# A change to a kernel

A Trainium2 kernel in Tile for eight cores. Each change is traced through the code before it is run; then its result is given, and at the end why.

## The inputs

From the reference program:

~~~python
D_MODEL = 1024
BATCH = 1
SEQ = 512
DEPTH = 1
N_MIXERS = 2
EPS = 1e-6
POOL_WINDOWS = (2, 4, 8, 16)
POOL_GROUPS = 4
POOL_GC = D_MODEL // POOL_GROUPS
MLSTM_HEADS = 8
MLSTM_DV = D_MODEL // MLSTM_HEADS
MLSTM_DQK = MLSTM_DV // 2
QK_W = MLSTM_HEADS * MLSTM_DQK
V_W = MLSTM_HEADS * MLSTM_DV
IN_W = 2 * QK_W + 2 * V_W + 2 * MLSTM_HEADS
CONV_K = 4
CHUNK = 64
N_GROUPS = 4
EXPERTS_PER_GROUP = 4
N_EXPERTS = N_GROUPS * EXPERTS_PER_GROUP
TOP_K = 2
D_FF_EXPERT = D_MODEL // 2
N_POOL = (DEPTH + N_MIXERS - 1) // N_MIXERS
N_MLSTM = DEPTH // N_MIXERS
kernel_name = "hybrid_pool_mlstm_hmoe"
_drawn_inputs = setup_float32
def setup_float32(seed: int = 0) -> dict:
    key = jax.random.key(0)
    ks = jax.random.split(key, 20)
    D = D_MODEL
    f32 = jnp.float32
    nrm = lambda k, shape, s: jax.random.normal(k, shape, f32) * s
    b_f = (jnp.tile(jnp.linspace(3.0, 6.0, MLSTM_HEADS, dtype=f32)[None], (N_MLSTM, 1))
           + nrm(ks[8], (N_MLSTM, MLSTM_HEADS), 0.1))
    return {
        "x": nrm(ks[0], (BATCH, SEQ, D), 1.0),
        "mix_norm": 1.0 + nrm(ks[1], (DEPTH, D), 0.02),
        "pool_w": nrm(ks[2], (N_POOL, POOL_GROUPS, POOL_GC, POOL_GC), POOL_GC ** -0.5),
        "pool_scale": 1.0 + nrm(ks[3], (N_POOL, D), 0.02),
        "w_in": nrm(ks[4], (N_MLSTM, D, IN_W), D ** -0.5),
        "conv_w": nrm(ks[5], (N_MLSTM, CONV_K, 2 * QK_W), CONV_K ** -0.5),
        "conv_b": nrm(ks[6], (N_MLSTM, 2 * QK_W), 0.01),
        "gate_bias_i": nrm(ks[7], (N_MLSTM, MLSTM_HEADS), 0.01),
        "gate_bias_f": b_f,
        "head_norm": 1.0 + nrm(ks[9], (N_MLSTM, V_W), 0.02),
        "w_out": nrm(ks[10], (N_MLSTM, V_W, D), V_W ** -0.5),
        "ffn_norm": 1.0 + nrm(ks[11], (DEPTH, D), 0.02),
        "w_group_router": nrm(ks[12], (DEPTH, D, N_GROUPS), D ** -0.5),
        "b_group_router": nrm(ks[13], (DEPTH, N_GROUPS), 0.01),
        "w_expert_router": nrm(ks[14], (DEPTH, D, N_EXPERTS), D ** -0.5),
        "b_expert_router": nrm(ks[15], (DEPTH, N_EXPERTS), 0.01),
        "w_gate": nrm(ks[16], (DEPTH, N_EXPERTS, D, D_FF_EXPERT), D ** -0.5),
        "w_up": nrm(ks[17], (DEPTH, N_EXPERTS, D, D_FF_EXPERT), D ** -0.5),
        "w_down": nrm(ks[18], (DEPTH, N_EXPERTS, D_FF_EXPERT, D), D_FF_EXPERT ** -0.5),
        "final_norm": 1.0 + nrm(ks[19], (D,), 0.02),
    }
def setup_float32(seed=0):
    import zlib
    import numpy as np
    out = dict(_drawn_inputs(seed))
    spreads = {}
    factors = {'b_group_router': 7.232,
     'b_expert_router': 19.464,
     'final_norm': 8.014,
     'pool_scale': 3.102,
     'ffn_norm': 3.166}
    for name, (base, spread) in spreads.items():
        noise = np.random.default_rng([zlib.crc32(name.encode()), seed]).standard_normal(out[name].shape)
        drawn = base * np.exp(spread * noise) if base else spread * noise
        out[name] = __import__('jax').numpy.asarray(drawn.astype(out[name].dtype))
    for name, factor in factors.items():
        out[name] = (out[name] * factor).astype(out[name].dtype)
    return out
def setup_inputs():
    return {k: jnp.asarray(v).astype(jnp.bfloat16) for k, v in setup_float32(0).items()}
~~~

## The kernel

This version passes the check below.

~~~python
import numpy as np
from concourse import bass, mybir
from concourse.libnrt import PhysicalAddress, logical_to_physical_core_id
from concourse.kernels.custom_comms.operand import get_peer_info
ALL = ("core_a", "core_b", "hbm")
BF = mybir.dt.bfloat16
F32 = mybir.dt.float32
ALU = mybir.AluOpType
ACTF = mybir.ActivationFunctionType
AX = mybir.AxisListType
POOL = mybir.EngineType.Pool
G8 = [list(range(8))]
D = 1024
T = 512
WINDOWS = (2, 4, 8, 16)
E = 96
EPS = 1e-6
def input_shard_spec():
    return {
        "w_gate": (None, ALL, None, None),
        "w_up": (None, ALL, None, None),
        "w_down": (None, ALL, None, None),
    }
def _phys(arm, r):
    lg = arm.logical - arm.logical % 8 + r
    p = logical_to_physical_core_id(lg, arm.node_id_4, trn_type="TRN2")
    return PhysicalAddress.from_phys(p % 128, node_id=arm.node_id_4)
def _peer(arm, r):
    return get_peer_info(arm.pa, _phys(arm, r))
def _incs(arm, senders):
    return sum(
        bin(get_peer_info(_phys(arm, r), arm.pa).peer_dma_mask).count("1") for r in senders
    )
def _pool_matrix():
    b = np.zeros((2, 80, 4, 64), np.float32)
    for first in range(2):
        base = 0 if first == 0 else 64
        for gi, w in enumerate(WINDOWS):
            for t in range(64):
                cnt = min(base + t + 1, w)
                for dt in range(w):
                    src = t - dt
                    if src >= 0:
                        b[first, src, gi, t] += 1.0 / cnt
                    elif first == 1:
                        b[first, 80 + src, gi, t] += 1.0 / cnt
                b[first, t, gi, t] -= 1.0
    sel = np.zeros((2, 80, 64), np.float32)
    sel[0, 0:64] = np.eye(64)
    sel[1, 16:80] = np.eye(64)
    b = b.reshape(2, 80, 256)
    b[1] = np.concatenate([b[1, 64:80], b[1, 0:64]], 0)
    return np.concatenate([b, sel], 2).reshape(2 * 80, 320)
def _consts_bf():
    c = np.zeros((128, 608), np.float32)
    c[:, 0:128] = np.triu(np.ones((128, 128)), 1)
    c[:, 128:256] = 1.0
    c[:, 256:352] = np.arange(1, 97)[None, :]
    c[:, 352:608] = (np.arange(2)[:, None, None] * 16 + np.zeros((1, 8, 1)) + np.arange(16)[None, None, :]).reshape(1, 256)
    return c
def kernel(tc, ins, outs):
    import ml_dtypes
    nc = tc.nc
    out = outs[0][0]
    V, A, P, PE = nc.vector, nc.scalar, nc.gpsimd, nc.tensor
    x = ins["x"][0]
    cbf_d = nc.inline_tensor(_consts_bf().astype(ml_dtypes.bfloat16), name="cbf_d")
    id_d = nc.inline_tensor(np.eye(128).astype(ml_dtypes.bfloat16), name="id_d")
    b_d = nc.inline_tensor(_pool_matrix(), name="b_d")
    pid = nc.sync.partition_id()
    with tc.sbuf_pool(name="sb", bufs=1) as sb, tc.psum_pool(name="ps", bufs=1) as ps, tc.manual_schedule():
        def bank(i, shape, dt, name):
            return ps.tile(shape, dt, name=name, tag=f"b{i}")
        epst = sb.tile([128, 1], F32, name="epst")
        wz = sb.tile([128, 512], BF, name="wz")
        xts = sb.tile([128, 8, 128], BF, name="xts")
        dummy = sb.tile([1, 1], F32, name="dummy")
        V.memset(wz[:], 1.0)
        V.memset(epst[:], EPS)
        V.memset(xts[:, :, 80:128], 0.0)
        vpid = nc.vector.partition_id()
        dmb = [None]
        def warm(n, b=7):
            if not n:
                return
            if dmb[0] is None or dmb[0][0] != b:
                dmb[0] = (b, bank(b, [128, 512], F32, f"dmb{b}"))
            for _ in range(n):
                PE.matmul(dmb[0][1][:], lhsT=wz[:, 0:128], rhs=wz[:], start=True, stop=True)
        ident_t = sb.tile([128, 128], BF, name="ident")
        A.dma_start(ident_t[:], id_d[:, :])
        ident = ident_t[:]
        pw = [sb.tile([128, 4, 256], BF, name=f"pw{h}") for h in range(2)]
        def ld_pw(q, h):
            q.dma_start(pw[h][:], ins["pool_w"][0][2 * h:2 * h + 2].rearrange("g (k p) d -> p (g k) d", p=128))
        ld_pw(A, 0)
        A.activation(dummy[:], epst[0:1, :], ACTF.Sqrt)
        vecs = sb.tile([24, 128], BF, name="vecs")
        wrg = sb.tile([8, 128, 4], BF, name="wrg")
        rb = sb.tile([64, 20], BF, name="rb")
        wr = sb.tile([128, 8, 20], BF, name="wr")
        P.dma_start(wrg[:], ins["w_group_router"][0].rearrange("(k p) e -> k p e", p=128))
        P.dma_start(vecs[0:8, :], ins["ffn_norm"][0].rearrange("(k p) -> k p", p=128))
        P.dma_start(vecs[8:16, :], ins["pool_scale"][0].rearrange("(k p) -> k p", p=128))
        P.dma_start(vecs[16:24, :], ins["mix_norm"][0].rearrange("(k p) -> k p", p=128))
        P.dma_start(rb[:, 0:4], ins["b_group_router"][0:1, :].to_broadcast([64, 4]))
        P.dma_start(rb[:, 4:20], ins["b_expert_router"][0:1, :].to_broadcast([64, 16]))
        notfirst = (pid + 7) // 8
        xt = sb.tile([80, D], BF, name="xt")
        nc.sync.dma_start(xt[:], x[bass.ds((pid * 64 + 433 - notfirst * 16) % 433, 80), :])
        nc.sync.dma_start(wr[:, :, 4:20], ins["w_expert_router"][0].rearrange("(k p) e -> p k e", p=128))
        b_sb = sb.tile([80, 320], F32, name="b_sb")
        nc.sync.dma_start(b_sb[:], b_d[bass.ds(notfirst * 80, 80), :])
        ld_pw(nc.sync, 1)
        scb = sb.tile([128, D], BF, name="scb")
        nc.sync.dma_start(scb[:], ins["pool_scale"][0:1, :].to_broadcast([128, D]))
        cbf = sb.tile([128, 608], BF, name="cbf")
        nc.sync.dma_start(cbf[:], cbf_d[:, :])
        ffnb = sb.tile([64, D], BF, name="ffnb")
        nc.sync.dma_start(ffnb[:], ins["ffn_norm"][0:1, :].to_broadcast([64, D]))
        ustrict = cbf[:, 0:128]
        ones = cbf[:, 128:256]
        iotae = cbf[:, 256:352]
        iotas = cbf[:, 352:608]
        wg_d, wu_d, wd_d = ins["w_gate"][0], ins["w_up"][0], ins["w_down"][0]
        wg = [[sb.tile([128, 4, 512], BF, name=f"wg{e}{h}") for h in range(2)] for e in range(2)]
        wu = [[sb.tile([128, 4, 512], BF, name=f"wu{e}{h}") for h in range(2)] for e in range(2)]
        wd = [[sb.tile([128, 4, 512], BF, name=f"wd{e}{h}") for h in range(2)] for e in range(2)]
        def ldw(t, src):
            nc.sync.dma_start(t[:], src.rearrange("(k p) f -> p k f", p=128))
        def ldh(t, src, h):
            ldw(t[h], src[h * 512:(h + 1) * 512, :])
        ldh(wg[0], wg_d[0], 0)
        ldh(wg[0], wg_d[0], 1)
        ldh(wu[0], wu_d[0], 0)
        ldh(wu[0], wu_d[0], 1)
        ldh(wg[1], wg_d[1], 0)
        PIECES = ((0, 512), (512, 256), (768, 256))
        QUART = ((0, 0), (0, 256), (1, 0), (2, 0))
        xin = [sb.tile([128, 2, 512], BF, name=f"xin{h}") for h in range(2)]
        msk = sb.tile([128, 2, 16], BF, name="msk")
        win = sb.tile([128, 2, 16], BF, name="win")
        yret = [sb.tile([128, 2, n], BF, name=f"yret{o}") for o, n in PIECES]
        fin = [sb.tile([64, 8, 256], BF, name=f"fin{h}") for h in range(4)]
        def rsq(dst, a, b, c):
            if c is not None:
                V.tensor_scalar(b, b, c, None, op0=ALU.add)
            A.activation(dst, a, ACTF.Sqrt, bias=b)
            V.reciprocal(dst, dst)
        warm(6)
        junk = sb.tile([128, 512], BF, name="junk")
        junk2 = sb.tile([128, 512], BF, name="junk2")
        ssx = sb.tile([80, 2], F32, name="ssx")
        rx = sb.tile([80, 1], F32, name="rx")
        bp = sb.tile([80, 320], BF, name="bp")
        bpf = sb.tile([80, 256], F32, name="bpf")
        A.activation(junk[0:80, :], xt[:, 0:512], ACTF.Square, scale=1 / 32, accum_out=ssx[:, 0:1])
        V.scalar_tensor_tensor(junk2[0:80, :], xt[:, 512:1024], 1 / 1024, xt[:, 512:1024],
                               op0=ALU.mult, op1=ALU.mult, accum_out=ssx[:, 1:2])
        V.tensor_scalar(ssx[:, 1:2], ssx[:, 1:2], EPS, None, op0=ALU.add)
        A.activation(rx[:], ssx[:, 0:1], ACTF.Sqrt, bias=ssx[:, 1:2])
        pwt = [sb.tile([128, 4, 256], BF, name=f"pwt{h}") for h in range(2)]
        pwp = [bank(1 + hh, [128, 4, 256], BF, f"pwp{hh}") for hh in range(2)]
        def tr_pw(hh):
            for gd in range(4):
                g2, dd = gd // 2, gd % 2
                for kk in range(2):
                    PE.transpose(pwp[hh][:, gd, kk * 128:(kk + 1) * 128],
                                 pw[hh][:, g2 * 2 + kk, dd * 128:(dd + 1) * 128], ident)
        w1v = sb.tile([128, 2, 8, 20], F32, name="w1v")
        whl = sb.tile([128, 2, 8, 40], BF, name="whl")
        vc = sb.tile([128, 3, 8], F32, name="vc")
        mixc = vc[:, 2, :]
        tr_pw(0)
        vep = bank(3, [128, 3, 8], BF, "vep")
        wrp = bank(6, [128, 4, 8], BF, "wrp")
        PE.transpose(vep[:].rearrange("p a b -> p (a b)"), vecs[:], ident[0:24, 0:24])
        for e in range(4):
            PE.transpose(wrp[:, e, :], wrg[:, :, e], ident[0:8, 0:8])
        xtp = bank(0, [128, 8, 80], BF, "xtp")
        for k in range(8):
            PE.transpose(xtp[:, k, :], xt[:, k * 128:(k + 1) * 128], ident[0:80, 0:80])
        V.tensor_copy(vc[:], vep[:])
        V.tensor_copy(bp[:, 256:320], b_sb[:, 256:320])
        V.tensor_tensor(vc[:, 1, :], vc[:, 1, :], vc[:, 0, :], op=ALU.mult)
        V.tensor_copy(wr[:, :, 0:4], wrp[:].rearrange("p e k -> p k e"))
        V.reciprocal(rx[:], rx[:])
        A.copy(pwt[0][:], pwp[0][:])
        A.copy(xts[:, :, 0:80], xtp[:])
        hps = [bank(4 + h, [64, 512], F32, f"hps{h}") for h in range(2)]
        ssh = sb.tile([64, 2], F32, name="ssh")
        rh = sb.tile([64, 1], F32, name="rh")
        for h in range(2):
            PE.matmul(hps[h][:], lhsT=bp[:, 256:320], rhs=xt[:, h * 512:(h + 1) * 512], start=True, stop=False)
        tr_pw(1)
        A.copy(pwt[1][:], pwp[1][:])
        V.tensor_tensor(w1v[:, 1], wr[:], vc[:, 1, :].unsqueeze(2).to_broadcast([128, 8, 20]), op=ALU.mult)
        V.tensor_scalar(bp[:, 0:256], b_sb[:, 0:256], rx[:], None, op0=ALU.mult)
        V.tensor_copy(whl[:, 1, :, 0:20], w1v[:, 1])
        V.tensor_tensor(w1v[:, 0], wr[:], vc[:, 0, :].unsqueeze(2).to_broadcast([128, 8, 20]), op=ALU.mult)
        V.tensor_tensor(whl[:, 1, :, 20:40], w1v[:, 1], whl[:, 1, :, 0:20], op=ALU.subtract)
        V.tensor_copy(whl[:, 0, :, 0:20], w1v[:, 0])
        A.activation(bpf[:], b_sb[:, 0:256], ACTF.Copy, scale=rx[:])
        pws = [sb.tile([128, 2, 2, 256], BF, name=f"pws{h}") for h in range(2)]
        scb4 = scb[:].rearrange("p (g d) -> p g d", g=4).unsqueeze(2).to_broadcast([128, 4, 2, 256])
        def mk_pws(eng, h):
            eng.tensor_tensor(pws[h][:], pw[h][:].rearrange("p (g k) d -> p g k d", k=2),
                              scb4[:, 2 * h:2 * h + 2], op=ALU.mult)
        mk_pws(P, 0)
        ptp = bank(3, [128, 8, 64], F32, "ptp")
        for k in range(8):
            PE.matmul(ptp[:, k, :], lhsT=xt[:, k * 128:(k + 1) * 128],
                      rhs=bp[:, (k // 2) * 64:(k // 2 + 1) * 64], start=True, stop=True)
        pts = sb.tile([128, 8, 64], BF, name="pts")
        V.tensor_tensor(pts[:], ptp[:], mixc.unsqueeze(2).to_broadcast([128, 8, 64]), op=ALU.mult)
        mk_pws(V, 1)
        V.tensor_tensor(whl[:, 0, :, 20:40], w1v[:, 0], whl[:, 0, :, 0:20], op=ALU.subtract)
        warm(2)
        def mix(h):
            for g2 in range(2):
                for kk in range(2):
                    PE.matmul(hps[h][:, g2 * 256:(g2 + 1) * 256], lhsT=pts[:, (h * 2 + g2) * 2 + kk, :],
                              rhs=pws[h][:, g2, kk, :], start=False, stop=(g2 == 1 and kk == 1))
            A.activation(junk[0:64, :], hps[h][:], ACTF.Square, scale=1 / 32, accum_out=ssh[:, h:h + 1])
        mps = bank(6, [128, 8, 20], F32, "mps")
        for g in range(4):
            for kk in range(2):
                n = 0
                for dd in range(2):
                    for w in range(2):
                        PE.matmul(mps[:, g * 2 + kk, :],
                                  lhsT=pwt[g // 2][:, (g % 2) * 2 + dd, kk * 128:(kk + 1) * 128],
                                  rhs=whl[:, 1, g * 2 + dd, 20 * w:20 * w + 20], start=(n == 0), stop=(n == 3))
                        n += 1
        mix(1)
        mix(0)
        w2 = sb.tile([128, 8, 20], F32, name="w2")
        w2hl = sb.tile([128, 8, 40], BF, name="w2hl")
        V.tensor_tensor(w2[:], mps[:], mixc.unsqueeze(2).to_broadcast([128, 8, 20]), op=ALU.mult)
        V.tensor_copy(w2hl[:, :, 0:20], w2[:])
        V.tensor_tensor(w2hl[:, :, 20:40], w2[:], w2hl[:, :, 0:20], op=ALU.subtract)
        V.tensor_scalar(ssh[:, 1:2], ssh[:, 1:2], EPS, None, op0=ALU.add)
        ups = bank(0, [128, 4, 20], F32, "ups")
        ups4 = bank(1, [128, 20], F32, "ups4")
        for k in range(8):
            for i in range(2):
                PE.matmul(ups[:, k // 2, :], lhsT=xts[:, k, :], rhs=w2hl[:, k, 20 * i:20 * i + 20],
                          start=(k % 2 == 0 and i == 0), stop=(k % 2 == 1 and i == 1))
        for k in range(8):
            for i in range(2):
                PE.matmul(ups4[:], lhsT=xts[:, k, :], rhs=whl[:, 0, k, 20 * i:20 * i + 20],
                          start=(k == 0 and i == 0), stop=(k == 7 and i == 1))
        us = sb.tile([80, 4, 20], F32, name="us")
        us4 = sb.tile([80, 20], F32, name="us4")
        V.tensor_copy(us[:], ups[0:80])
        V.tensor_copy(us4[:], ups4[0:80])
        lps = bank(2, [64, 20], F32, "lps")
        for g in range(4):
            PE.matmul(lps[:], lhsT=bpf[:, g * 64:(g + 1) * 64], rhs=us[:, g, :], start=(g == 0), stop=False)
        PE.matmul(lps[:], lhsT=b_sb[:, 256:320], rhs=us4[:], start=False, stop=True)
        xn = sb.tile([64, D], BF, name="xn")
        hr = sb.tile([64, D], BF, name="hr")
        lg = sb.tile([64, 20], F32, name="lg")
        rsq(rh[:], ssh[:, 0:1], ssh[:, 1:2], None)
        for h in (1, 0):
            sl = slice(h * 512, h * 512 + 512)
            A.activation(hr[:, sl], hps[h][:], ACTF.Copy, scale=rh[:])
            P.tensor_tensor(xn[:, sl], hr[:, sl], ffnb[:, sl], op=ALU.mult)
        A.activation(dummy[:], epst[0:1, :], ACTF.Exp)
        warm(7)
        V.scalar_tensor_tensor(lg[:], lps[:], rh[:], rb[:], op0=ALU.mult, op1=ALU.add)
        ngm = sb.tile([64, 1], F32, name="ngm")
        V.tensor_reduce(ngm[:], lg[:, 0:4], axis=AX.X, op=ALU.max, negate=True)
        gex = sb.tile([64, 4], F32, name="gex")
        gsum = sb.tile([64, 1], F32, name="gsum")
        A.activation(gex[:], lg[:, 0:4], ACTF.Exp, bias=ngm[:], accum_out=gsum[:])
        gneg = sb.tile([64, 4], F32, name="gneg")
        V.tensor_scalar(gneg[:], lg[:, 0:4], ngm[:], 0.0, op0=ALU.add, op1=ALU.is_lt)
        elm = sb.tile([64, 4, 4], F32, name="elm")
        V.scalar_tensor_tensor(elm[:], gneg[:].unsqueeze(2).to_broadcast([64, 4, 4]), -1e30,
                               lg[:, 4:20].rearrange("p (a b) -> p a b", a=4), op0=ALU.mult, op1=ALU.add)
        elf = elm[:].rearrange("p a b -> p (a b)")
        m8 = sb.tile([64, 8], F32, name="m8")
        pmx = sb.tile([64, 8], F32, name="pmx")
        V.tensor_reduce(pmx[:], elm[:].rearrange("p a (c b) -> p (a c) b", b=2), axis=AX.X, op=ALU.max)
        V.max(m8[:], elf)
        mask8 = sb.tile([64, 8], BF, name="mask8")
        V.tensor_scalar(mask8[:], pmx[:], m8[:, 1:2], None, op0=ALU.is_ge)
        pps = bank(0, [64, 8], F32, "pps")
        c8 = sb.tile([64, 8], BF, name="c8")
        V.tensor_scalar(c8[:], pmx[:], m8[:, 1:2], 64.0, op0=ALU.is_lt, op1=ALU.mult)
        PE.matmul(pps[:], lhsT=ustrict[0:64, 0:64], rhs=mask8[:], start=True, stop=False)
        PE.matmul(pps[:], lhsT=ident[0:64, 0:64], rhs=c8[:], start=False, stop=True)
        warm(0)
        nm1 = sb.tile([64, 1], F32, name="nm1")
        V.tensor_scalar(nm1[:], m8[:, 0:1], -1.0, None, op0=ALU.mult)
        sel16 = sb.tile([64, 16], BF, name="sel16")
        V.tensor_scalar(sel16[:], elf, m8[:, 1:2], None, op0=ALU.is_ge)
        eex = sb.tile([64, 16], F32, name="eex")
        A.activation(eex[:], elf, ACTF.Exp, bias=nm1[:])
        pd = sb.tile([64, 2, 8, 16], BF, name="pd")
        V.tensor_tensor(pd[:], iotas[0:64, :].rearrange("p (j s q) -> p j s q", j=2, s=8),
                        pps[:].unsqueeze(1).unsqueeze(3).to_broadcast([64, 2, 8, 16]), op=ALU.is_equal)
        def pdj(j):
            return pd[:, j].rearrange("p s q -> p (s q)")
        def a2a(cc, dst, src, sem):
            return cc.remote_dma_broadcast_einops(
                dst, src, remote_sem=sem, rearrange="R (S p) j c -> S (R p) j c", sizes={"p": 16})
        hf = sb.tile([64, D], BF, name="hf")
        msnd = sb.tile([128, 2, 16], BF, name="msnd")
        wsnd = sb.tile([128, 2, 16], BF, name="wsnd")
        xsnd = [sb.tile([128, 2, 512], BF, name=f"xsnd{h}") for h in range(2)]
        pret = sb.tile([128, 2, 64], BF, name="pret")
        fnb = sb.tile([64, D], BF, name="fnb")
        with tc.collective(replica_groups=G8, shared_outs=[msk[:], win[:], xin[0][:], xin[1][:]], sems=4,
                           stream="disp") as cc:
            sps = [[bank((1, 2, 3, 6)[h * 2 + j], [128, 512], F32, f"sps{h}{j}") for j in range(2)] for h in range(2)]
            def rows(src, name):
                t = bank(0, [128, 2, 16], F32, name)
                for j in range(2):
                    PE.matmul(t[:, j, :], lhsT=pdj(j), rhs=src, start=True, stop=True)
                return t
            def disp(h):
                for j in range(2):
                    PE.matmul(sps[h][j][:], lhsT=pdj(j), rhs=xn[:, h * 512:(h + 1) * 512], start=True, stop=True)
            mps_ = rows(sel16[:], "mrow")
            disp(1)
            A.copy(msnd[:], mps_[:])
            im = a2a(cc, msk[:], msnd[:], cc.sems[0])
            disp(0)
            warm(5)
            A.copy(xsnd[1][:, 0, :], sps[1][0][:])
            V.tensor_copy(xsnd[1][:, 1, :], sps[1][1][:])
            i2 = a2a(cc, xin[1][:], xsnd[1][:], cc.sems[2])
            A.copy(xsnd[0][:, 0, :], sps[0][0][:])
            V.tensor_copy(xsnd[0][:, 1, :], sps[0][1][:])
            i1 = a2a(cc, xin[0][:], xsnd[0][:], cc.sems[1])
            e2 = sb.tile([64, 16], F32, name="e2")
            esum = sb.tile([64, 1], F32, name="esum")
            V.scalar_tensor_tensor(e2[:], elf, m8[:, 1:2], eex[:], op0=ALU.is_ge, op1=ALU.mult, accum_out=esum[:])
            rden = sb.tile([64, 1], F32, name="rden")
            V.tensor_tensor(rden[:], esum[:], gsum[:], op=ALU.mult)
            V.reciprocal(rden[:], rden[:])
            comb = sb.tile([64, 16], BF, name="comb")
            V.tensor_scalar(comb[:], e2[:], rden[:], None, op0=ALU.mult)
            wps = rows(comb[:], "wrow")
            A.copy(wsnd[:], wps[:])
            i0 = a2a(cc, win[:], wsnd[:], cc.sems[3])
            V.tensor_copy(wg[1][1][0:1, 0, 0:1], xsnd[0][0:1, 1, 0:1])
            ldh(wg[1], wg_d[1], 1)
            ldh(wu[1], wu_d[1], 0)
            ldh(wu[1], wu_d[1], 1)
            for e, h in ((0, 0), (0, 1), (1, 0), (1, 1)):
                ldw(wd[e][h], wd_d[e][:, h * 512:(h + 1) * 512])
            nc.sync.dma_start(fnb[:], ins["final_norm"][:].unsqueeze(0).to_broadcast([64, D]))
            for h in range(2):
                A.copy(hf[:, h * 512:(h + 1) * 512], hps[h][:])
            cc.wait_inc(cc.sems[0], im, acquire=[msk[:]])
            cc.wait_inc(cc.sems[2], i2, acquire=[xin[1][:]])
            cc.wait_inc(cc.sems[1], i1, acquire=[xin[0][:]])
            cc.wait_inc(cc.sems[3], i0, acquire=[win[:]])
        for h in range(4):
            P.memset(fin[h][:], 0.0)
        mk = sb.tile([128, 2, 2], BF, name="mk")
        V.tensor_copy(mk[:], msk[:, :, bass.ds(vpid * 2, 2)])
        qps = bank(0, [128, 2, 2], F32, "qps")
        PE.matmul(qps[:, 0, :], lhsT=ustrict, rhs=mk[:, 0, :], start=True, stop=True)
        PE.matmul(qps[:, 1, :], lhsT=ustrict, rhs=mk[:, 1, :], start=True, stop=False)
        PE.matmul(qps[:, 1, :], lhsT=ones, rhs=mk[:, 0, :], start=False, stop=True)
        prp = bank(1, [128, 2, 64], BF, "prp")
        for j in range(2):
            PE.transpose(prp[:, j, :], pdj(j), ident[0:64, 0:64])
        A.copy(pret[:], prp[:])
        warm(5)
        pos = sb.tile([128, 2, 2], BF, name="pos")
        V.scalar_tensor_tensor(pos[:], qps[:], 1.0, mk[:], op0=ALU.add, op1=ALU.mult)
        pg = sb.tile([128, 2, 2, E], BF, name="pg")
        V.tensor_tensor(pg[:], iotae.unsqueeze(1).unsqueeze(1).to_broadcast([128, 2, 2, E]),
                        pos[:].unsqueeze(3).to_broadcast([128, 2, 2, E]), op=ALU.is_equal)
        wmc = sb.tile([128, 2, 2], BF, name="wmc")
        xe = [sb.tile([128, 2, 2, E], BF, name=f"xe{kp}") for kp in range(4)]
        for kp in (2, 3, 0, 1):
            xps = bank(2 + kp, [128, 2, 2 * E], F32, f"xps{kp}")
            for k2 in range(2):
                k = kp * 2 + k2
                for j in range(2):
                    PE.matmul(xps[:, k2, :], lhsT=xin[k // 4][:, j, (k % 4) * 128:(k % 4 + 1) * 128],
                              rhs=pg[:, j].rearrange("p e s -> p (e s)"), start=(j == 0), stop=(j == 1))
            (A.copy if kp % 2 == 0 else V.tensor_copy)(
                xe[kp][:].rearrange("p k e s -> p k (e s)"), xps[:])
        cps = bank(0, [E, 2, 2, 128], BF, "cps")
        for e in range(2):
            for j in range(2):
                PE.transpose(cps[:, e, j, :], pg[:, j, e, :], ident)
        cmb = sb.tile([E, 2, 2, 128], BF, name="cmb")
        A.copy(cmb[:], cps[:])
        act = [[sb.tile([128, 2, E], BF, name=f"act{e}{fp}") for fp in range(2)] for e in range(2)]
        th = sb.tile([128, 2, 4, E], F32, name="th")
        t1 = sb.tile([128, 2, 4, E], F32, name="t1")
        for e in range(2):
            for fp in range(2):
                bb = ((6, 7), (2, 3))[fp] if e == 0 else ((0, 1), (6, 7))[fp]
                hg = bank(bb[0], [128, 2, E], F32, f"hg{e}{fp}")
                hu = bank(bb[1], [128, 2, E], F32, f"hu{e}{fp}")
                for dst, w in ((hg, wg[e]), (hu, wu[e])):
                    for f2 in range(2):
                        ft = fp * 2 + f2
                        for k in (4, 5, 6, 7, 0, 1, 2, 3):
                            PE.matmul(dst[:, f2, :], lhsT=w[k // 4][:, k % 4, ft * 128:(ft + 1) * 128],
                                      rhs=xe[k // 2][:, k % 2, e, :], start=(k == 4), stop=(k == 3))
                if e == 0 and fp == 0:
                    V.tensor_copy(wmc[:], win[:, :, bass.ds(vpid * 2, 2)])
                    wcp = bank(4, [E, 2], F32, "wcp")
                    for e_ in range(2):
                        for j in range(2):
                            PE.matmul(wcp[:, e_:e_ + 1], lhsT=pg[:, j, e_, :], rhs=wmc[:, j, e_:e_ + 1], start=(j == 0), stop=(j == 1))
                    wcol = sb.tile([E, 2], F32, name="wcol")
                    V.tensor_scalar(wcol[:], wcp[:], 0.5, None, op0=ALU.mult)
                fs = slice(fp * 2, fp * 2 + 2)
                A.activation(th[:, e, fs], hg[:], ACTF.Tanh, scale=0.5)
                V.scalar_tensor_tensor(t1[:, e, fs], th[:, e, fs], 1.0, hg[:], op0=ALU.add, op1=ALU.mult)
                V.tensor_tensor(act[e][fp][:], t1[:, e, fs], hu[:], op=ALU.mult)
        A.activation(dummy[:], epst[0:1, :], ACTF.Sqrt)
        ye = [[sb.tile([E, n], BF, name=f"ye{e}{o}") for o, n in PIECES] for e in range(2)]
        ysnd = [sb.tile([128, 2, n], BF, name=f"ysnd{o}") for o, n in PIECES]
        vpp = [None] * 4
        with tc.collective(replica_groups=G8, shared_outs=[t[:] for t in yret], sems=3, stream="ret") as cc:
            ysp = [None] * 3
            def down(e, o, n, b):
                yep = bank(b, [E, n], F32, f"yep{e}{o}")
                for q in range(4):
                    PE.matmul(yep[:], lhsT=act[e][q // 2][:, q % 2, :], rhs=wd[e][o // 512][:, q, o % 512:o % 512 + n],
                              start=(q == 0), stop=(q == 3))
                return yep
            def ev(eng, dst, src, e):
                if eng is A:
                    A.activation(dst, src, ACTF.Copy, scale=wcol[:, e:e + 1])
                else:
                    V.tensor_scalar(dst, src, wcol[:, e:e + 1], None, op0=ALU.mult)
            def comb_rows(e, i, js=(0, 1)):
                for j in js:
                    PE.matmul(ysp[i][j][:], lhsT=cmb[:, e, j, :], rhs=ye[e][i][:], start=(e == 0), stop=(e == 1))
            def send(i):
                V.tensor_copy(ysnd[i][:, 0, :], ysp[i][0][:])
                A.copy(ysnd[i][:, 1, :], ysp[i][1][:])
                return a2a(cc, yret[i][:], ysnd[i][:], cc.sems[i])
            def mk(i, j, b):
                return bank(b, [128, PIECES[i][1]], F32, f"ysp{i}{j}")
            ya = down(0, 0, 512, 4)
            ev(A, ye[0][0][:], ya[:], 0)
            yb = down(0, 512, 512, 5)
            ev(V, ye[0][1][:], yb[:, 0:256], 0)
            ev(V, ye[0][2][:], yb[:, 256:512], 0)
            ysp[0] = [mk(0, 0, 0), mk(0, 1, 1)]
            ysp[1] = [mk(1, 0, 2), mk(1, 1, 3)]
            ya = down(1, 0, 512, 6)
            ev(A, ye[1][0][:], ya[:], 1)
            comb_rows(0, 0)
            comb_rows(0, 1)
            comb_rows(1, 0)
            i0 = send(0)
            yb = down(1, 512, 256, 4)
            ev(V, ye[1][1][:], yb[:], 1)
            ysp[2] = [mk(2, 0, 7), None]
            comb_rows(0, 2, (0,))
            yc = down(1, 768, 256, 5)
            ysp[2][1] = mk(2, 1, 6)
            comb_rows(1, 1)
            ev(A, ye[1][2][:], yc[:], 1)
            comb_rows(0, 2, (1,))
            comb_rows(1, 2)
            i1 = send(1)
            i2 = send(2)
            for q in range(4):
                vpp[q] = bank((0, 1, 5, 3)[q], [64, 256], F32, f"vp{q}")
                PE.matmul(vpp[q][:], lhsT=ident[0:64, 0:64], rhs=hf[:, q * 256:(q + 1) * 256], start=True, stop=False)
            warm(0, b=4)
            cc.wait_inc(cc.sems[0], i0, acquire=[yret[0][:]])
            cc.wait_inc(cc.sems[1], i1, acquire=[yret[1][:]])
            cc.wait_inc(cc.sems[2], i2, acquire=[yret[2][:]])
        ssv = sb.tile([64, 4], F32, name="ssv")
        rv = sb.tile([64, 1], F32, name="rv")
        rva = sb.tile([64, 1], F32, name="rva")
        vf = [sb.tile([64, 256], BF, name=f"vf{q}") for q in range(4)]
        vs = sb.tile([64, 256], F32, name="vs")
        for q, (i, o) in enumerate(QUART):
            for j in range(2):
                PE.matmul(vpp[q][:], lhsT=pret[:, j, :], rhs=yret[i][:, j, o:o + 256], start=False, stop=(j == 1))
        def sq(q):
            A.activation(junk[0:64, 0:256], vpp[q][:], ACTF.Square, scale=1 / 32, accum_out=ssv[:, q:q + 1])
        def vmul(q):
            V.tensor_tensor(vf[q][:], vpp[q][:], fnb[:, q * 256:(q + 1) * 256], op=ALU.mult)
        sq(0)
        V.tensor_copy(vs[:], vpp[1][:])
        V.scalar_tensor_tensor(junk2[0:64, 0:256], vs[:], 1 / 1024, vs[:], op0=ALU.mult, op1=ALU.mult,
                               accum_out=ssv[:, 1:2])
        P.tensor_tensor(vf[1][:], vs[:], fnb[:, 256:512], op=ALU.mult)
        V.tensor_scalar(rva[:], ssv[:, 0:1], ssv[:, 1:2], EPS, op0=ALU.add, op1=ALU.add)
        sq(2)
        V.tensor_tensor(rva[:], rva[:], ssv[:, 2:3], op=ALU.add)
        sq(3)
        A.activation(rv[:], ssv[:, 3:4], ACTF.Sqrt, bias=rva[:])
        vmul(0)
        V.reciprocal(rv[:], rv[:])
        with tc.collective(replica_groups=G8, shared_outs=[f[:] for f in fin], sems=4, stream="fin") as cc:
            def move(hs, first):
                for arm in tc.SwitchCoreId([POOL], n=128):
                    r = arm.logical % 8
                    if r:
                        pr = _peer(arm, 0)
                        for h in hs:
                            cc.remote_dma(fin[h][:, r, :], fin[h][:, 0, :], remote_sem=cc.sems[h], pid=pr.peer_pid,
                                          routing_id=pr.peer_routing_id, dma_engine_mask=pr.peer_dma_mask)
                    else:
                        if first:
                            cc.wait_entry_barrier(synchronizes=[f[:] for f in fin])
                        for h in hs:
                            cc.wait_inc(cc.sems[h], _incs(arm, range(1, 8)), acquire=[fin[h][:]])
            A.activation(fin[1][:, 0, :], vf[1][:], ACTF.Copy, scale=rv[:])
            V.tensor_scalar(fin[0][:, 0, :], vf[0][:], rv[:], None, op0=ALU.mult)
            for q in (2, 3):
                V.scalar_tensor_tensor(fin[q][:, 0, :], vpp[q][:], rv[:], fnb[:, q * 256:(q + 1) * 256],
                                       op0=ALU.mult, op1=ALU.mult)
            move((0, 1, 2, 3), True)
        for h in range(4):
            nc.sync.dma_start(out[:, h * 256:(h + 1) * 256].rearrange("(r p) c -> p r c", r=8), fin[h][:])
~~~

## The check

Each version is built for the chip and then run in the instruction-level simulator with its race detector on. The run must end, and the outputs must be finite and agree with the reference within bounds. A version can fail by a data race, a semaphore race, a deadlock, NaN or inf, wrong values, a read of memory that it has not written, or a refusal by the build. The simulator fills memory that was never written with NaN and refuses most reads of bytes that still belong to an earlier tile. Tile gives a tile its slot at its first write; tiles of one tag take their slots in the order in which the code first writes them, while other ready work may be reordered; a deadlock over slots is found when the kernel is built.

## Change 1, to the kernel above

~~~diff
--- before.py
+++ after.py
@@ -14,13 +14,10 @@
 T = 512
 WINDOWS = (2, 4, 8, 16)
 E = 96
+ROWS = 32
 EPS = 1e-6
 def input_shard_spec():
-    return {
-        "w_gate": (None, ALL, None, None),
-        "w_up": (None, ALL, None, None),
-        "w_down": (None, ALL, None, None),
-    }
+    return {}
 def _phys(arm, r):
     lg = arm.logical - arm.logical % 8 + r
     p = logical_to_physical_core_id(lg, arm.node_id_4, trn_type="TRN2")
@@ -126,15 +123,16 @@
         wg = [[sb.tile([128, 4, 512], BF, name=f"wg{e}{h}") for h in range(2)] for e in range(2)]
         wu = [[sb.tile([128, 4, 512], BF, name=f"wu{e}{h}") for h in range(2)] for e in range(2)]
         wd = [[sb.tile([128, 4, 512], BF, name=f"wd{e}{h}") for h in range(2)] for e in range(2)]
+        e0 = pid * 2
         def ldw(t, src):
             nc.sync.dma_start(t[:], src.rearrange("(k p) f -> p k f", p=128))
         def ldh(t, src, h):
             ldw(t[h], src[h * 512:(h + 1) * 512, :])
-        ldh(wg[0], wg_d[0], 0)
-        ldh(wg[0], wg_d[0], 1)
-        ldh(wu[0], wu_d[0], 0)
-        ldh(wu[0], wu_d[0], 1)
-        ldh(wg[1], wg_d[1], 0)
+        ldh(wg[0], wg_d[bass.ds(e0, 1)][0], 0)
+        ldh(wg[0], wg_d[bass.ds(e0, 1)][0], 1)
+        ldh(wu[0], wu_d[bass.ds(e0, 1)][0], 0)
+        ldh(wu[0], wu_d[bass.ds(e0, 1)][0], 1)
+        ldh(wg[1], wg_d[bass.ds(e0 + 1, 1)][0], 0)
         PIECES = ((0, 512), (512, 256), (768, 256))
         QUART = ((0, 0), (0, 256), (1, 0), (2, 0))
         xin = [sb.tile([128, 2, 512], BF, name=f"xin{h}") for h in range(2)]
@@ -301,18 +299,54 @@
         pd = sb.tile([64, 2, 8, 16], BF, name="pd")
         V.tensor_tensor(pd[:], iotas[0:64, :].rearrange("p (j s q) -> p j s q", j=2, s=8),
                         pps[:].unsqueeze(1).unsqueeze(3).to_broadcast([64, 2, 8, 16]), op=ALU.is_equal)
+        ovf = sb.tile([128, 8], F32, name="ovf")
+        ovo = sb.tile([64, 1], BF, name="ovo")
+        V.scalar_tensor_tensor(ovf[0:64, :], pps[:], float(ROWS) - 0.5, mask8[:], op0=ALU.is_ge, op1=ALU.mult)
+        V.tensor_reduce(ovo[:], ovf[0:64, :], axis=AX.X, op=ALU.max)
         def pdj(j):
             return pd[:, j].rearrange("p s q -> p (s q)")
         def a2a(cc, dst, src, sem):
             return cc.remote_dma_broadcast_einops(
                 dst, src, remote_sem=sem, rearrange="R (S p) j c -> S (R p) j c", sizes={"p": 16})
         hf = sb.tile([64, D], BF, name="hf")
+        ovb = sb.tile([128, 1], BF, name="ovb")
+        fl1 = sb.tile([1, 4], F32, name="fl1")
+        flg = sb.tile([1, 8, 4], F32, name="flg")
+        fli = sb.tile([1, 1], mybir.dt.int32, name="fli")
         msnd = sb.tile([128, 2, 16], BF, name="msnd")
         wsnd = sb.tile([128, 2, 16], BF, name="wsnd")
         xsnd = [sb.tile([128, 2, 512], BF, name=f"xsnd{h}") for h in range(2)]
         pret = sb.tile([128, 2, 64], BF, name="pret")
         fnb = sb.tile([64, D], BF, name="fnb")
-        with tc.collective(replica_groups=G8, shared_outs=[msk[:], win[:], xin[0][:], xin[1][:]], sems=4,
+        mk = sb.tile([128, 2, 2], BF, name="mk")
+        pos = sb.tile([128, 2, 2], BF, name="pos")
+        pg = sb.tile([128, 2, 2, E], BF, name="pg")
+        wmc = sb.tile([128, 2, 2], BF, name="wmc")
+        xe = [sb.tile([128, 2, 2, E], BF, name=f"xe{kp}") for kp in range(4)]
+        def slots():
+            V.tensor_copy(mk[:], msk[:, :, bass.ds(vpid * 2, 2)])
+            qps = bank(0, [128, 2, 2], F32, "qps")
+            PE.matmul(qps[:, 0, :], lhsT=ustrict, rhs=mk[:, 0, :], start=True, stop=True)
+            PE.matmul(qps[:, 1, :], lhsT=ustrict, rhs=mk[:, 1, :], start=True, stop=False)
+            PE.matmul(qps[:, 1, :], lhsT=ones, rhs=mk[:, 0, :], start=False, stop=True)
+            prp = bank(1, [128, 2, 64], BF, "prp")
+            for j in range(2):
+                PE.transpose(prp[:, j, :], pdj(j), ident[0:64, 0:64])
+            A.copy(pret[:], prp[:])
+            warm(5)
+            V.scalar_tensor_tensor(pos[:], qps[:], 1.0, mk[:], op0=ALU.add, op1=ALU.mult)
+            V.tensor_tensor(pg[:], iotae.unsqueeze(1).unsqueeze(1).to_broadcast([128, 2, 2, E]),
+                            pos[:].unsqueeze(3).to_broadcast([128, 2, 2, E]), op=ALU.is_equal)
+        def gather(kp):
+            xps = bank(2 + kp, [128, 2, 2 * E], F32, f"xps{kp}")
+            for k2 in range(2):
+                k = kp * 2 + k2
+                for j in range(2):
+                    PE.matmul(xps[:, k2, :], lhsT=xin[k // 4][:, j, (k % 4) * 128:(k % 4 + 1) * 128],
+                              rhs=pg[:, j].rearrange("p e s -> p (e s)"), start=(j == 0), stop=(j == 1))
+            (A.copy if kp % 2 == 0 else V.tensor_copy)(
+                xe[kp][:].rearrange("p k e s -> p k (e s)"), xps[:])
+        with tc.collective(replica_groups=G8, shared_outs=[msk[:], win[:], xin[0][:], xin[1][:], flg[:]], sems=5,
                            stream="disp") as cc:
             sps = [[bank((1, 2, 3, 6)[h * 2 + j], [128, 512], F32, f"sps{h}{j}") for j in range(2)] for h in range(2)]
             def rows(src, name):
@@ -347,11 +381,11 @@
             A.copy(wsnd[:], wps[:])
             i0 = a2a(cc, win[:], wsnd[:], cc.sems[3])
             V.tensor_copy(wg[1][1][0:1, 0, 0:1], xsnd[0][0:1, 1, 0:1])
-            ldh(wg[1], wg_d[1], 1)
-            ldh(wu[1], wu_d[1], 0)
-            ldh(wu[1], wu_d[1], 1)
+            ldh(wg[1], wg_d[bass.ds(e0 + 1, 1)][0], 1)
+            ldh(wu[1], wu_d[bass.ds(e0 + 1, 1)][0], 0)
+            ldh(wu[1], wu_d[bass.ds(e0 + 1, 1)][0], 1)
             for e, h in ((0, 0), (0, 1), (1, 0), (1, 1)):
-                ldw(wd[e][h], wd_d[e][:, h * 512:(h + 1) * 512])
+                ldw(wd[e][h], wd_d[bass.ds(e0 + e, 1)][0][:, h * 512:(h + 1) * 512])
             nc.sync.dma_start(fnb[:], ins["final_norm"][:].unsqueeze(0).to_broadcast([64, D]))
             for h in range(2):
                 A.copy(hf[:, h * 512:(h + 1) * 512], hps[h][:])
@@ -359,35 +393,22 @@
             cc.wait_inc(cc.sems[2], i2, acquire=[xin[1][:]])
             cc.wait_inc(cc.sems[1], i1, acquire=[xin[0][:]])
             cc.wait_inc(cc.sems[3], i0, acquire=[win[:]])
+            slots()
+            for kp in (2, 3):
+                gather(kp)
+            V.tensor_reduce(ovf[:, 0:1], pos[:].rearrange("p a b -> p (a b)"), axis=AX.X, op=ALU.max)
+            V.tensor_scalar(ovb[:], ovf[:, 0:1], float(E), None, op0=ALU.is_gt)
+            flp = bank(1, [1, 1], F32, "flp")
+            PE.matmul(flp[:], lhsT=ovb[:], rhs=ones[:, 0:1], start=True, stop=False)
+            PE.matmul(flp[:], lhsT=ovo[:], rhs=ones[0:64, 0:1], start=False, stop=True)
+            for kp in (0, 1):
+                gather(kp)
+            V.memset(fl1[:], 0.0)
+            V.tensor_copy(fl1[:, 0:1], flp[:])
+            fi = cc.remote_dma_broadcast_einops(flg[:], fl1[:], remote_sem=cc.sems[4], repeat="R p f -> S p R f")
+            cc.wait_inc(cc.sems[4], fi, acquire=[flg[:]])
         for h in range(4):
             P.memset(fin[h][:], 0.0)
-        mk = sb.tile([128, 2, 2], BF, name="mk")
-        V.tensor_copy(mk[:], msk[:, :, bass.ds(vpid * 2, 2)])
-        qps = bank(0, [128, 2, 2], F32, "qps")
-        PE.matmul(qps[:, 0, :], lhsT=ustrict, rhs=mk[:, 0, :], start=True, stop=True)
-        PE.matmul(qps[:, 1, :], lhsT=ustrict, rhs=mk[:, 1, :], start=True, stop=False)
-        PE.matmul(qps[:, 1, :], lhsT=ones, rhs=mk[:, 0, :], start=False, stop=True)
-        prp = bank(1, [128, 2, 64], BF, "prp")
-        for j in range(2):
-            PE.transpose(prp[:, j, :], pdj(j), ident[0:64, 0:64])
-        A.copy(pret[:], prp[:])
-        warm(5)
-        pos = sb.tile([128, 2, 2], BF, name="pos")
-        V.scalar_tensor_tensor(pos[:], qps[:], 1.0, mk[:], op0=ALU.add, op1=ALU.mult)
-        pg = sb.tile([128, 2, 2, E], BF, name="pg")
-        V.tensor_tensor(pg[:], iotae.unsqueeze(1).unsqueeze(1).to_broadcast([128, 2, 2, E]),
-                        pos[:].unsqueeze(3).to_broadcast([128, 2, 2, E]), op=ALU.is_equal)
-        wmc = sb.tile([128, 2, 2], BF, name="wmc")
-        xe = [sb.tile([128, 2, 2, E], BF, name=f"xe{kp}") for kp in range(4)]
-        for kp in (2, 3, 0, 1):
-            xps = bank(2 + kp, [128, 2, 2 * E], F32, f"xps{kp}")
-            for k2 in range(2):
-                k = kp * 2 + k2
-                for j in range(2):
-                    PE.matmul(xps[:, k2, :], lhsT=xin[k // 4][:, j, (k % 4) * 128:(k % 4 + 1) * 128],
-                              rhs=pg[:, j].rearrange("p e s -> p (e s)"), start=(j == 0), stop=(j == 1))
-            (A.copy if kp % 2 == 0 else V.tensor_copy)(
-                xe[kp][:].rearrange("p k e s -> p k (e s)"), xps[:])
         cps = bank(0, [E, 2, 2, 128], BF, "cps")
         for e in range(2):
             for j in range(2):
@@ -408,6 +429,9 @@
                         for k in (4, 5, 6, 7, 0, 1, 2, 3):
                             PE.matmul(dst[:, f2, :], lhsT=w[k // 4][:, k % 4, ft * 128:(ft + 1) * 128],
                                       rhs=xe[k // 2][:, k % 2, e, :], start=(k == 4), stop=(k == 3))
+                if e == 1 and fp == 0:
+                    V.tensor_reduce(ovf[0:1, 0:1], flg[:].rearrange("p a b -> p (a b)"), axis=AX.X, op=ALU.max)
+                    V.tensor_copy(fli[:], ovf[0:1, 0:1])
                 if e == 0 and fp == 0:
                     V.tensor_copy(wmc[:], win[:, :, bass.ds(vpid * 2, 2)])
                     wcp = bank(4, [E, 2], F32, "wcp")
@@ -421,6 +445,49 @@
                 V.scalar_tensor_tensor(t1[:, e, fs], th[:, e, fs], 1.0, hg[:], op0=ALU.add, op1=ALU.mult)
                 V.tensor_tensor(act[e][fp][:], t1[:, e, fs], hu[:], op=ALU.mult)
         A.activation(dummy[:], epst[0:1, :], ACTF.Sqrt)
+        def fallback():
+            rv_ = nc.values_load(fli[0:1, 0:1], min_val=0, max_val=1024)
+            with tc.If(rv_ > 0):
+                xnt = sb.tile([128, 8, 64], BF, name="xnt")
+                fg = sb.tile([128, 8, 512], BF, name="fg")
+                fu = sb.tile([128, 8, 512], BF, name="fu")
+                fd = sb.tile([128, 4, D], BF, name="fd")
+                fth = sb.tile([128, 256], F32, name="fth")
+                fact = sb.tile([128, 4, 64], BF, name="fact")
+                fcb = sb.tile([64, 16], F32, name="fcb")
+                yacc = sb.tile([64, D], F32, name="yacc")
+                xnp = bank(2, [128, 8, 64], BF, "xnp")
+                for k in range(8):
+                    PE.transpose(xnp[:, k, :], xn[:, k * 128:(k + 1) * 128], ident[0:64, 0:64])
+                V.tensor_copy(xnt[:], xnp[:])
+                V.tensor_scalar(fcb[:], comb[:], 0.5, None, op0=ALU.mult)
+                V.memset(yacc[:], 0.0)
+                with tc.For_i(0, 16, 1) as ei:
+                    nc.sync.dma_start(fg[:], wg_d[bass.ds(ei, 1)][0].rearrange("(k p) f -> p k f", p=128))
+                    nc.sync.dma_start(fu[:], wu_d[bass.ds(ei, 1)][0].rearrange("(k p) f -> p k f", p=128))
+                    nc.sync.dma_start(fd[:], wd_d[bass.ds(ei, 1)][0].rearrange("(k p) f -> p k f", p=128))
+                    fgp = bank(4, [128, 4, 64], F32, "fgp")
+                    fup = bank(5, [128, 4, 64], F32, "fup")
+                    for dst, w in ((fgp, fg), (fup, fu)):
+                        for ft in range(4):
+                            for k in range(8):
+                                PE.matmul(dst[:, ft, :], lhsT=w[:, k, ft * 128:(ft + 1) * 128], rhs=xnt[:, k, :],
+                                          start=(k == 0), stop=(k == 7))
+                    A.activation(fth[:], fgp[:].rearrange("p a b -> p (a b)"), ACTF.Tanh, scale=0.5)
+                    V.scalar_tensor_tensor(fth[:], fth[:], 1.0, fgp[:].rearrange("p a b -> p (a b)"),
+                                           op0=ALU.add, op1=ALU.mult)
+                    V.tensor_tensor(fact[:].rearrange("p a b -> p (a b)"), fth[:],
+                                    fup[:].rearrange("p a b -> p (a b)"), op=ALU.mult)
+                    for h in range(2):
+                        fyp = bank(6 + h, [64, 512], F32, f"fyp{h}")
+                        for q in range(4):
+                            PE.matmul(fyp[:], lhsT=fact[:, q, :], rhs=fd[:, q, h * 512:(h + 1) * 512],
+                                      start=(q == 0), stop=(q == 3))
+                        V.scalar_tensor_tensor(yacc[:, h * 512:(h + 1) * 512], fyp[:], fcb[:, bass.ds(ei, 1)],
+                                               yacc[:, h * 512:(h + 1) * 512], op0=ALU.mult, op1=ALU.add)
+                V.tensor_tensor(hf[:], hf[:], yacc[:], op=ALU.add)
+                V.memset(pret[:], 0.0)
+                A.activation(dummy[:], epst[0:1, :], ACTF.Sqrt)
         ye = [[sb.tile([E, n], BF, name=f"ye{e}{o}") for o, n in PIECES] for e in range(2)]
         ysnd = [sb.tile([128, 2, n], BF, name=f"ysnd{o}") for o, n in PIECES]
         vpp = [None] * 4
@@ -471,6 +538,7 @@
             comb_rows(1, 2)
             i1 = send(1)
             i2 = send(2)
+            fallback()
             for q in range(4):
                 vpp[q] = bank((0, 1, 5, 3)[q], [64, 256], F32, f"vp{q}")
                 PE.matmul(vpp[q][:], lhsT=ident[0:64, 0:64], rhs=hf[:, q * 256:(q + 1) * 256], start=True, stop=False)
~~~

### Trace

1. Hunks in order.
   - Adds `ROWS = 32` and empties the shard spec.
   - Weight loads take `e0 = pid * 2` and index DRAM with `bass.ds`.
   - `ovf`, `ovo` are added after `pd`, reading `pps` (bank 0) and `mask8`.
   - `ovb`, `fl1`, `flg`, `fli` are new; `mk`, `pos`, `pg`, `wmc`, `xe` move up; `slots()` and `gather()` are defined; collective "disp" gets `flg[:]` and a fifth semaphore.
   - `slots()`, the gathers, the flag matmuls (`flp`, bank 1), a flag broadcast and its wait are put inside "disp"; the old block is removed.
   - `fli` is computed at e=1, fp=0.
   - `fallback()` is defined with SBUF tiles and banks 2, 4, 5, 6, 7, and called in "ret" after `send(2)`.

2. Weight addressing. With no spec entry, an input is whole on each core, as `x` is: it is indexed for all 512 rows. So `w_gate[0]` has 16 experts. The largest start is 7*2+1 = 15, plus 1 gives 16, inside the bound. The pid range 0..7 is already relied on by `msk[:, :, bass.ds(vpid * 2, 2)]`, whose end is 16. `pid` comes from `nc.sync`, and every weight load is on `nc.sync`. Under the old shards core r held experts 2r and 2r+1, and `mk` columns 2r, 2r+1 match. This closes.

3. Is 32 the right row limit? `iotas` holds `j*16+q`, j<2, q<16, so positions 0..31. `pps` is a strict prefix count plus 64 for an unselected pair. A selected token at position 32 gives 32 ≥ 31.5, times mask 1. Position 31 gives 0. An unselected entry is multiplied by 0. The `ovf` instruction has one PSUM input and one SBUF input, which the Trainium skill's PSUM page allows for VectorE. The next tenant of bank 0 is `mrow`, first written after the `ovf` read in code order. `ovf` is written over 64x8 before the reduce reads it. `ovo` is a bf16 result of a max, not a sum, with values 0 or 1; nothing accumulates in low precision.

4. Moved tiles: is anything read under a name before it is written? `slots()` writes `mk` from `msk`, then `qps`, `pret`, `pos`, `pg`. It is called after `cc.wait_inc(cc.sems[0], im, acquire=[msk[:]])` and the three others. `gather` reads `xin`, acquired by those waits. The later `def mk(i, j, b)` rebinds the name in the same function scope, which the closure would see, but `slots()` has run by then. `wmc` is written at e=0, fp=0 from `win`, acquired earlier.

5. Banks in the moved part. Bank 0: `pps`, `mrow`, `wrow`, `qps`, `cps`; each is read before the next is written in code order (`wrow` by `A.copy(wsnd)`, `qps` by the `pos` instruction). Bank 1: `sps00`, `prp`, `flp`, then `hu00`'s neighbours only at e=1 (`hg10` is 0, `hu10` is 1). `prp` is read by `A.copy(pret)` and `flp` by `V.tensor_copy(fl1)`, both before e=1. Banks 4, 5 for gather(2), gather(3): the last reads of `hps` are the `hf` copies, written before the waits. Banks 2, 3 held `sps01` and `sps10`, evacuated before the sends. Bank 7 remains the `dmb7` tile through `warm(5)`, then goes to `hu00`. No cycle.

6. Flag matmuls. `lhsT=ovb[:]` is [128,1] bf16, `rhs=ones[:, 0:1]` [128,1]; the second uses [64,1] with `ones[0:64, 0:1]`. Both start at partition 0; output is [1,1]. `start=True` then `start=False, stop=True` is a proper chain. The largest value is 128+64 = 192. `ovb` compares the row maximum of `pos` with 96; `pos` is bf16, and its whole numbers near 97 are exact. All of `fl1` is written: memset of four, then element 0.

7. Flag exchange. Source [1,4] per core goes to `flg` [1,8,4]: "R p f -> S p R f" gives each receiver eight separate 16-byte pieces, so writers do not overlap. Could the cores wait on one another in a ring? The flag is sent after the four data waits, and those depend only on sends issued before any wait; no data send depends on a flag. Semaphore 4 has one broadcast and one wait. `flg` is read only after its acquire. How the builder lays out a 16-byte broadcast is not printed.

8. `fli`: the reduce takes 32 elements of `flg`, all written, into `ovf[0:1, 0:1]`, after `ovb` has read that column on the same engine in code order. Tile orders that pair. A cast copy gives int32. The value is at most 192, below `max_val=1024`. All cores see the same eight flags, so they take the same branch.

9. Is the branch taken? The base version passes with E=96 and 32 rows per pair, where an overflow would have dropped tokens. Per core, 64 tokens spread over four groups give about 16 per group, and a pair gets about 13 of them; 32 is far off. Per expert, 512*2/16 = 64 on average against 96; the bias spreads, 0.07 and 0.19, are small beside unit logits. The flag is 0 as far as the inputs show.

10. Does the branch build? SBUF growth in bytes: `fg`, `fu`, `fd` 3*8192 = 24576; `yacc` 4096; `xnt`, `fth` 2048; `fact` 512; small ones under 400; about 31.5 KB. The base: weights 49152, `fin` 16384, the rest roughly 80 KB, about 146 KB. The sum, near 178 KB, is well under 208 KiB. PSUM: `xnp` 1024 B, `fgp`, `fup` 1024 B, `fyp` 2048 B; each fits one bank. Operands: `fth` (SBUF) with `fgp` (PSUM); `fact` from `fth` and `fup`; `yacc` with `fyp`; one PSUM tensor each. `xn`, `comb`, `hf` live in tags of their own, so they are still valid.

11. Slots around the branch. Bank 2 had `ysp[1][0]`, bank 6 `ysp[2][1]`, bank 7 `ysp[2][0]`, all read by `send(1)` or `send(2)` ahead of the call. Bank 4 `yb` and bank 5 `yc` were read by `ev`. After the branch `vpp` takes 0, 1, 5, 3; bank 5's `fup` is last read within the loop. Nothing allocated in the branch waits on a tile released only after it.

12. Skipped path. `hf` and `pret` then keep their earlier values, and nothing reads `yacc` or another branch tile outside the branch. If taken, `hf` gains all 16 experts' sum, with 0.5 in `fcb` matching `wcol`, and `pret` becomes zero, which cancels the returned rows. Both paths are consistent. Does the loop's semaphore reset touch the in-flight "ret" sends? That code does not run with flag 0. Runtime control flow inside a collective already occurs in `move`, with `tc.SwitchCoreId`, though on Pool only.

13. Weighing. No certain fault was met. The riskiest new access is the `flg` read, closed by `cc.wait_inc(cc.sems[4], fi, acquire=[flg[:]])`. What remains is a build refusal of the `tc.If` with its inner `For_i` under manual scheduling within "ret", or of the small broadcast; the printed lines show no reason for either. The forecast is a pass.

Verdict before the run: it passes the check (chance of passing: 74 in 100).

### Result

The version passed the check.

## Why change 1 passed

A near version deadlocked:

~~~text
concourse.bass_interp.DeadlockException: Deadlock detected!
Tile pps_390 (needed by I-393, InstMatmult from kernel.py::290) is waiting for a slot of tag 'b7' of pool 'ps' (bufs=1); all of that tag's slots are held by dmb7_169.
If the tiles on a line above must be live at the same time, raise bufs= for their tag or give some of them another tag.
Core 0, ins I-394, InstMatmult from kernel.py::291 deadlocked waiting for instruction I-393, InstMatmult from kernel.py::290 to start in instruction I-394
Core 0, ins I-402, InstTensorTensor from kernel.py::300 deadlocked waiting for instruction I-394, InstMatmult from kernel.py::291 to complete in instruction I-402
[cut]
~~~

From that version to this one (the hunks that bear on the fault; 2 others are left out):

~~~diff
--- before.py
+++ after.py
@@ -285,5 +285,5 @@
         mask8 = sb.tile([64, 8], BF, name="mask8")
         V.tensor_scalar(mask8[:], pmx[:], m8[:, 1:2], None, op0=ALU.is_ge)
-        pps = bank(7, [64, 8], F32, "pps")
+        pps = bank(0, [64, 8], F32, "pps")
         c8 = sb.tile([64, 8], BF, name="c8")
         V.tensor_scalar(c8[:], pmx[:], m8[:, 1:2], 64.0, op0=ALU.is_lt, op1=ALU.mult)
@@ -300,4 +300,8 @@
         V.tensor_tensor(pd[:], iotas[0:64, :].rearrange("p (j s q) -> p j s q", j=2, s=8),
                         pps[:].unsqueeze(1).unsqueeze(3).to_broadcast([64, 2, 8, 16]), op=ALU.is_equal)
+        ovf = sb.tile([128, 8], F32, name="ovf")
+        ovo = sb.tile([64, 1], BF, name="ovo")
+        V.scalar_tensor_tensor(ovf[0:64, :], pps[:], float(ROWS) - 0.5, mask8[:], op0=ALU.is_ge, op1=ALU.mult)
+        V.tensor_reduce(ovo[:], ovf[0:64, :], axis=AX.X, op=ALU.max)
         def pdj(j):
             return pd[:, j].rearrange("p s q -> p (s q)")
@@ -375,6 +377,4 @@
             V.reciprocal(rden[:], rden[:])
             comb = sb.tile([64, 16], BF, name="comb")
-            V.scalar_tensor_tensor(ovf[0:64, :], pps[:], float(ROWS) - 0.5, mask8[:], op0=ALU.is_ge, op1=ALU.mult)
-            V.tensor_reduce(ovo[:], ovf[0:64, :], axis=AX.X, op=ALU.max)
             V.tensor_scalar(comb[:], e2[:], rden[:], None, op0=ALU.mult)
             wps = rows(comb[:], "wrow")
@@ -399,5 +399,5 @@
             V.tensor_reduce(ovf[:, 0:1], pos[:].rearrange("p a b -> p (a b)"), axis=AX.X, op=ALU.max)
             V.tensor_scalar(ovb[:], ovf[:, 0:1], float(E), None, op0=ALU.is_gt)
-            flp = bank(7, [1, 1], F32, "flp")
+            flp = bank(1, [1, 1], F32, "flp")
             PE.matmul(flp[:], lhsT=ovb[:], rhs=ones[:, 0:1], start=True, stop=False)
             PE.matmul(flp[:], lhsT=ovo[:], rhs=ones[0:64, 0:1], start=False, stop=True)
~~~

The easiest place to break was the choice of PSUM bank for `pps`, which the new overflow test reads, and for the new `flp`. Every bank tag has one slot, and `warm` keeps one `dmb7` tile and goes on writing it: `warm(7)` stands before `pps`, `warm(5)` in "disp" and `warm(5)` in `slots()` after it.

The near version wrote `pps = bank(7, [64, 8], F32, "pps")`. Its message says `pps_390` waits for tag 'b7', "held by dmb7_169". That tile's last writes, the later `warm(5)` calls, come after `pps` in code order, which `tc.manual_schedule()` makes PE keep, so its slot cannot be released before `pps` needs it; I-394 and I-402 wait behind.

Here `pps = bank(0, [64, 8], F32, "pps")` avoids this. Bank 0 then goes to `mrow`, so its first write, in `mps_ = rows(sel16[:], "mrow")`, waits for every read of `pps`. The moved `V.scalar_tensor_tensor(ovf[0:64, :], pps[:], ...)` now stands right after `pd`, before it. In the near version that read stood after `mrow`'s write; leaving it there with bank 0 would likely have made `mrow` wait for a later reader (not run).

`flp` moved from bank 7 to bank 1, after `prp`, whose reader `A.copy(pret[:], prp[:])` comes earlier; the message does not name `flp`. The rule comes from the check's slot description and the message.

On a chip. No chip run of this version is shown, and a pass in the simulator leaves that open.

The trace in hindsight. The forecast was right. Step 5 decided it, with step 3 on `ovf` before `mrow`; it noted that `dmb7` lives through `warm(5)`, but not that this bars bank 7 for `pps`.

Step 3 holds, its counts included. Step 7's "sent after the four data waits" holds only as code order: here `cc.wait_inc` executes nothing by itself, and no read of `win` stands ahead of the flag's send, so the flag does not depend on the arrival of `win`.

Step 9 is wrong about "unit logits": the inputs scale `ffn_norm` by 3.166, so the router logits spread by about 3, which leaves the biases smaller still beside them. Its "The flag is 0" conclusion rests on estimated routing, since the routed counts are not printed. Step 10's "roughly 80 KB" is an estimate, as is its total; the pass settles only that the tiles fit. Step 7 left the 16-byte broadcast layout open; the pass settles that it builds and delivers here. The build of `tc.If` with `For_i` is settled too. The arithmetic of the branch is not shown by this run if the flag is 0.

To carry over. When a new PSUM tile takes a one-slot bank tag, list the earlier tenant's remaining uses, filler matmuls included, and place every read of the new tile before the next tenant's first write.
